# A change to a kernel

A Trainium2 kernel in raw Bass. Each change is traced through the code before it is run; then its result is given, and at the end why.

## The inputs

From the reference program:

~~~python
D_MODEL = 1024
BATCH = 1
SEQ = 512
DEPTH = 2
N_MIXERS = 2
N_RET_LAYERS = (DEPTH + 1) // 2
N_GDN_LAYERS = DEPTH // 2
RET_HEADS = 4
RET_QK_DIM = D_MODEL // RET_HEADS
RET_V_DIM = 2 * D_MODEL // RET_HEADS
RET_QK_W = RET_HEADS * RET_QK_DIM
RET_V_W = RET_HEADS * RET_V_DIM
RET_IN_W = 2 * RET_QK_W + 2 * RET_V_W
RET_CHUNK = 128
ROPE_BASE = 10000.0
GDN_HEADS = 8
GDN_K_DIM = D_MODEL // GDN_HEADS
GDN_V_DIM = D_MODEL // GDN_HEADS
GDN_QK_W = GDN_HEADS * GDN_K_DIM
GDN_V_W = GDN_HEADS * GDN_V_DIM
GDN_CONV_CH = 2 * GDN_QK_W + GDN_V_W
GDN_IN_W = GDN_CONV_CH + GDN_V_W + 2 * GDN_HEADS
GDN_CHUNK = 64
CONV_WIDTH = 4
D_FF = 4 * D_MODEL
EPS = 1e-6
kernel_name = "hybrid_retention_gated_deltanet_trunk"
_drawn_inputs = setup_inputs
def setup_inputs(seed: int = 0) -> dict:
    key = jax.random.key(seed)
    ks = jax.random.split(key, 16)
    nr, nd = N_RET_LAYERS, N_GDN_LAYERS
    nrm = jax.random.normal
    x = nrm(ks[0], (BATCH, SEQ, D_MODEL), jnp.float32)
    norm_gains = 1.0 + 0.02 * nrm(ks[1], (DEPTH, 4, D_MODEL), jnp.float32)
    ret_w_in = nrm(ks[2], (nr, D_MODEL, RET_IN_W), jnp.float32) * D_MODEL ** -0.5
    ret_gn_gain = 1.0 + 0.02 * nrm(ks[3], (nr, RET_V_W), jnp.float32)
    ret_w_out = nrm(ks[4], (nr, RET_V_W, D_MODEL), jnp.float32) * RET_V_W ** -0.5
    gdn_w_in = nrm(ks[5], (nd, D_MODEL, GDN_IN_W), jnp.float32) * D_MODEL ** -0.5
    gdn_conv_w = nrm(ks[6], (nd, CONV_WIDTH, GDN_CONV_CH), jnp.float32) * CONV_WIDTH ** -0.5
    gdn_a_log = jnp.log(jax.random.uniform(ks[7], (nd, GDN_HEADS), jnp.float32, 1.0, 16.0))
    dt = jnp.exp(jax.random.uniform(ks[8], (nd, GDN_HEADS), jnp.float32,
                                    float(np.log(1e-3)), float(np.log(1e-1))))
    gdn_dt_bias = dt + jnp.log(-jnp.expm1(-dt))
    gdn_norm_gain = 1.0 + 0.02 * nrm(ks[9], (nd, GDN_V_DIM), jnp.float32)
    gdn_w_out = nrm(ks[10], (nd, GDN_V_W, D_MODEL), jnp.float32) * GDN_V_W ** -0.5
    mlp_w_up = nrm(ks[11], (DEPTH, D_MODEL, D_FF), jnp.float32) * D_MODEL ** -0.5
    mlp_w_down = nrm(ks[12], (DEPTH, D_FF, D_MODEL), jnp.float32) * D_FF ** -0.5
    return {"x": x, "norm_gains": norm_gains,
            "ret_w_in": ret_w_in, "ret_gn_gain": ret_gn_gain, "ret_w_out": ret_w_out,
            "gdn_w_in": gdn_w_in, "gdn_conv_w": gdn_conv_w, "gdn_a_log": gdn_a_log,
            "gdn_dt_bias": gdn_dt_bias, "gdn_norm_gain": gdn_norm_gain, "gdn_w_out": gdn_w_out,
            "mlp_w_up": mlp_w_up, "mlp_w_down": mlp_w_down}
def setup_inputs(seed=0):
    import zlib
    import numpy as np
    out = dict(_drawn_inputs(seed))
    spreads = {}
    factors = {}
    for name, (base, spread) in spreads.items():
        noise = np.random.default_rng([zlib.crc32(name.encode()), seed]).standard_normal(out[name].shape)
        drawn = base * np.exp(spread * noise) if base else spread * noise
        out[name] = __import__('jax').numpy.asarray(drawn.astype(out[name].dtype))
    for name, factor in factors.items():
        out[name] = (out[name] * factor).astype(out[name].dtype)
    return out
~~~

## The kernel

This version passes the check below. Parts that the changes do not touch are left out, as marked.

~~~python
from contextlib import ExitStack
import numpy as np
import concourse.bass as bass
from concourse import mybir
F32 = mybir.dt.float32
F32R = mybir.dt.float32r
U8 = mybir.dt.uint8
BF16 = mybir.dt.bfloat16
ALU = mybir.AluOpType
ACT = mybir.ActivationFunctionType
AX = mybir.AxisListType
P = 128
D = 1024
T = 512
KT = D // P
TT = T // P
# ... lines 17 to 22 left out
CONV = 4
UNITS = GH * TT
BLOCK = 32
CK = 4
GC = 512
HALF_TILES = FF // 2 // P
def shape_constants():
    half = RQK // 2
    inv_freq = (np.float32(10000.0) ** (-np.arange(half, dtype=np.float32) / np.float32(half))).astype(np.float32)
    angle = (np.arange(T, dtype=np.float32)[None, :] * inv_freq[:, None]).astype(np.float32)
    rope = np.stack([np.cos(angle), np.sin(angle)], axis=1).astype(np.float32)
    gap = np.arange(T)[None, :] - np.arange(P)[:, None]
# ... lines 35 to 41 left out
    return {"rope": rope, "decay": decay, "square": square}
class Plan:
# ... lines 44 to 50 left out
    def tile(self, name, shape, dtype, at=None):
        size = int(np.prod(shape[1:])) * {U8: 1, BF16: 2}.get(dtype, 4)
        if at is None:
            at = self.place(size)
        return self.nc.alloc_sbuf_tensor_at(name, list(shape), dtype, offset=at)
def hybrid_trunk(nc, x, norm_gains, ret_w_in, ret_gn_gain, ret_w_out, gdn_w_in, gdn_conv_w, gdn_a_log,
                 gdn_dt_bias, gdn_norm_gain, gdn_w_out, mlp_w_up, mlp_w_down, rope_c, decay_c, square_c,
                 out):
    plan = Plan(nc)
    KB = 1024
    resid = plan.tile("resid", [P, TT, D], F32)
    act_at = plan.place(32 * KB)
    act_hi = plan.tile("act_hi", [P, KT, T], F32R, act_at)
    act_lo = plan.tile("act_lo", [P, KT, T], F32R, act_at + 16 * KB)
    w_raw = plan.tile("w_raw", [P, 2, CK, GC], F32)
    w_hi = plan.tile("w_hi", [P, 2, CK, GC], F32R)
    w_lo = plan.tile("w_lo", [P, 2, CK, GC], F32R)
    gains_at = plan.place(8 * KB)
    gains = plan.tile("gains", [P, 2, D], F32, gains_at)
# ... lines 70 to 74 left out
    SS_MIX, ROOT_MIX, SS_RES, ROOT_RES, NEWTON, RSTD_MIX, RSTD_RES, EPS_COL, SS_HALF, HALF_EPS = \
        0, 1, 2, 3, 4, 7, 8, 9, 10, 11
    eps = stat[:, EPS_COL, 0:1]
    big_at = plan.place(0)
    def big(name, shape, dtype, kb):
        made = plan.tile(name, shape, dtype, big_at + int(kb * KB))
        size = int(np.prod(shape[1:])) * {U8: 1, BF16: 2}.get(dtype, 4)
        assert big_at + int(kb * KB) + size <= nc.sbuf_usable_end
# ... lines 83 to 88 stand in the diff
    rope_tmp = big("rope_tmp", [P, 4, T], F32, 64)
    rope = big("rope", [P, 2, T], F32, 72)
    score = plan.tile("score", [P, 2, TT, T], F32, act_at)
    decay = plan.tile("decay", [P, RH, T], F32, act_at + 16 * KB)
    bn = plan.tile("bn", [P, RH * TT, 16], F32, act_at + 24 * KB)
    centred = plan.tile("centred", [P, 3, RV], F32, act_at + 26 * KB)
    BN_MEAN, BN_VAR, BN_ROOT, BN_NEWTON, BN_RSTD = 6, 7, 8, 9, 12
    y_hi = big("y_hi", [P, VT, T], F32R, 0)
    y_lo = big("y_lo", [P, VT, T], F32R, 32)
    hid_hi = big("hid_hi", [P, HALF_TILES, T], F32R, 0)
    hid_lo = big("hid_lo", [P, HALF_TILES, T], F32R, 32)
    relu = big("relu", [P, 4, T], F32, 64)
    side_hi = [big(f"side_hi{n}", [P, CK, GC], F32R, 8 * n) for n in range(4)]
    side_lo = [big(f"side_lo{n}", [P, CK, GC], F32R, 32 + 8 * n) for n in range(4)]
    HI = [w_hi[:, 0, :, :], w_hi[:, 1, :, :]] + [t[:, :, :] for t in side_hi]
    LO = [w_lo[:, 0, :, :], w_lo[:, 1, :, :]] + [t[:, :, :] for t in side_lo]
    TAIL_SLOTS = (0, 1, 0, 2)
    HEAD_SLOTS = [(0, 1, 4, 5), (0, 1, 3, 4), (0, 1, 3, 4), (0, 1, 4, 5)]
    relu_sq = big("relu_sq", [P, 4, T], F32, 72)
    gk = big("gk", [P, GH, T], F32, 0)
    gv = big("gv", [P, GH, T], F32, 16)
    gq = big("gq", [P, GH, T], F32, 32)
    gz = big("gz", [P, 2, TT, GC], F32, 48)
    neg_l_t = big("neg_l_t", [P, UNITS, P], F32, 64)
    k_tok = [plan.tile("k_tok0", [P, UNITS // 2, P], F32, gains_at), big("k_tok1", [P, UNITS // 2, P], F32, 64)]
    x_in = big("x_in", [P, GH, P], F32, 72)
    o_in = big("o_in", [P, GH, P], F32, 76)
    block_l = big("block_l", [P, BLOCK, BLOCK], F32, 56)
    block_tmp = big("block_tmp", [P, BLOCK, BLOCK], F32, 60)
    attn = big("attn", [P, UNITS, P], F32, 80)
    go_hi = big("go_hi", [P, KT, T], F32R, 0)
    go_lo = big("go_lo", [P, KT, T], F32R, 32)
    ba_hi = big("ba_hi", [P, KT, P], F32R, 32)
    ba_lo = big("ba_lo", [P, KT, P], F32R, 36)
    ba_t = big("ba_t", [P, T], F32, 56)
    ba_cols = big("ba_cols", [P, TT, 2 * GH], F32, 58)
    conv_rows = big("conv_rows", [CONV * 3 * KT, P], F32, 59)
    ba_raw = big("ba_raw", [P, KT, 2 * GH], F32, 96.25)
    col = big("col", [P, 13, UNITS], F32, 96.25)
    (BETA, G, NEG_GCUM, EXP_G, EXP_TOT, EXP_REST, SS_K, SS_Q, R_K, N_K, R_Q, S_U, S_V) = range(13)
    EXP_G_Q = SS_Q
    z_gain = big("z_gain", [P, P], F32, 97.875)
    conv_w = big("conv_w", [P, CONV, 3 * KT], F32, 98.875)
    head_rows = big("head_rows", [P, 4, GH], F32, 99.25)
    g_rows = big("g_rows", [UNITS, P], F32, 62)
# ... lines 134 to 145 left out
    on = plan.tile("on", [P, TT, 6, GH], F32, dump_at)
    tall = lambda b: b[:, :].rearrange("p (k t) -> p k t", k=4)
    count = [0, 0, 0]
    def take(groups, chunks):
        was = tuple(count)
        for n, more in enumerate((groups, groups * chunks, groups * (chunks - 1))):
            count[n] += more
        return was
    def take_mlp():
        return [(take(4, 2), take(2, 4)) for _ in range(2)]
    RET_QK, RET_V, RET_G, RET_OUT = take(4, 2), take(4, 2), take(4, 2), take(2, 4)
    MLP = [take_mlp()]
    GDN_K, GDN_V, GDN_Q, GDN_Z, GDN_OUT = (take(2, 2) for _ in range(5))
# ... lines 159 to 161 left out
    NEXT_GROUP = [0, MLP[0][0][0][0], GDN_K[0], MLP[1][0][0][0], count[0]]
    GAIN_ROWS = [(None, (0, 0)), ((0, 1), (0, 2)), ((0, 3), (1, 0)), ((1, 1), (1, 2)), ((1, 3), None)]
    GAINS_LANDED = [16, 48, 80, 112, 128]
    with ExitStack() as ctx:
        bank = [ctx.enter_context(nc.psum_tensor(f"bank{n}", [P, T], F32)) for n in range(8)]
        sems = {}
        def sem(name):
            if name not in sems:
                sems[name] = ctx.enter_context(nc.semaphore(name))
            return sems[name]
        NEAR, FAR = slice(0, P // 2), slice(P // 2, P)
        QUARTERS = [slice(n * BLOCK, (n + 1) * BLOCK) for n in range(P // BLOCK)]
        Q_BANK = (2, 3, 4, 5, 6, 7, 4, 5)
        def batch_units(batch):
            return slice(batch * UNITS // 2, (batch + 1) * UNITS // 2)
        def small_cells(i):
            return slice(i * BLOCK, (i + 1) * BLOCK)
        def pair_cells(i):
            return slice(i * 2 * BLOCK, (i + 1) * 2 * BLOCK)
# ... lines 181 to 193 left out
            def link(self, ins):
                self.n += 1
                ins.then_inc(self.sem, 1)
                self.eng.wait_ge(self.sem, self.n)
        w_landed = [sem("w_landed0"), sem("w_landed1")]
        w_high = sem("w_high")
        w_ready = sem("w_ready")
        chunk_used = sem("chunk_used")
        bank_full = sem("bank_full")
        emptied = sem("emptied")
        block = ctx.enter_context(nc.Block())
        @block.sync
        def _(sp):
            def stream(start, groups, w, chunks, col0=0):
                c0 = start[1]
                rows = w.rearrange("(k p) n -> p k n", p=P)
                def load(g, j, cols):
                    if c0 or not isinstance(g, int):
                        sp.wait_ge(w_ready, g * (2 * chunks) + 2 * (c0 + j - 1))
# ... lines 213 to 223 stand in the diff
            def stream_mlp(layer):
                for half, (up, down) in enumerate(MLP[layer]):
                    stream(up, 4, mlp_w_up[layer], 2, half * FF // 2)
                    stream(down, 2, mlp_w_down[layer, half * FF // 2:(half + 1) * FF // 2, :], 4)
            stream(RET_QK, 12, ret_w_in[0], 2)
            stream(RET_OUT, 2, ret_w_out[0], 4)
            sp.dma_start(ba_raw[:, :, :], gdn_w_in[0].rearrange("(k p) n -> p k n", p=P)[:, :, 4 * D:GDN_IN])\
# ... lines 231 to 236 left out
            for m in range(TT):
                sp.wait_ge(sem("residual_low"), 3 * TT + m + 1)
                sp.dma_start(out[0, m * P:(m + 1) * P, 0:GC], resid[:, m, 0:GC]).then_inc(sem("stored"), 16)
                sp.wait_ge(sem("residual_done"), 3 * TT + m + 1)
                sp.dma_start(out[0, m * P:(m + 1) * P, GC:D], resid[:, m, GC:D]).then_inc(sem("stored"), 16)
            sp.wait_ge(sem("stored"), 16 * 2 * TT)
        @block.gpsimd
        def _(pool):
            def low_part(raw, before, slot, pieces=1):
                for half in range(2):
                    pool.wait_ge(w_high, before + (half + 1))
# ... lines 248 to 254 stand in the diff
                with pool.Fori(first // 2, last // 2) as i:
# ... lines 256 to 262 stand in the diff
                    low_side(c + j, HEAD_SLOTS[b][j])
            def norm_share(b):
                for m in range(2):
                    if b:
                        pool.wait_ge(sem("residual_done"), TT * (b - 1) + m + 1)
                        pool.wait_ge(sem("acts_transposed"), TT * (b - 1) + m + 3)
                    else:
                        pool.wait_ge(sem(f"x_landed{m}"), 16)
                    pool.wait_ge(sem("gains_landed"), GAINS_LANDED[b])
# ... lines 272 to 277 stand in the diff
            for n in range(RH * TT):
                h, m = n // TT, n % TT
                pool.wait_ge(sem("y_centred"), n + 1)
                y = gate[:, m, h * RV:(h + 1) * RV]
                nc.gpsimd.tensor_tensor(y, y, centred[:, n % 3, :], ALU.mult).then_inc(sem("y_gated"), 1)
            low_parts(RET_OUT[1] + 2, FIRST_CHUNK[1] - 2)
# ... lines 284 to 326 left out
            low_part(0, 2 * GDN_OUT[1], 0)
            pool.wait_ge(emptied, 4 * GDN_OUT[0])
# ... lines 329 to 333 left out
            low_part(1, 2 * GDN_OUT[1] + 2, 1)
# ... lines 335 to 353 left out
        def _(pe):
# ... lines 355 to 358 left out
            def part(c, j, parity, chunks, m, features_out, a_hi, a_lo, tokens=slice(0, T), fresh=False, slot=None):
                hi, lo = HI[j % 2 if slot is None else slot], LO[j % 2 if slot is None else slot]
                mm = slice(m * P, (m + 1) * P)
                dst = bank[4 * parity + m][:, tokens] if features_out else bank[4 * parity + m][:, :]
                for kt in range(CK):
                    if fresh and kt % (CK // 2) == 0:
                        pe.wait_ge(w_ready, c * 2 + (2 * j + 1 + kt // (CK // 2)))
                    k = j * CK + kt
                    ends = (k == 0, k == chunks * CK - 1)
                    if features_out:
                        done = three(dst, hi[:, kt, mm], lo[:, kt, mm], a_hi[:, k, tokens], a_lo[:, k, tokens], *ends)
                    else:
                        done = three(dst, a_hi[:, k, mm], a_lo[:, k, mm], hi[:, kt, :], lo[:, kt, :], *ends)
                return done
            def group(c, parity, chunks, features_out, a_hi, a_lo, aside={}, tiles=None):
                for j in range(chunks):
                    if tiles is not None:
                        pe.wait_ge(tiles[0], tiles[1] + CK * (j + 1))
                    for m in range(4):
                        done = part(c, j, parity, chunks, m, features_out, a_hi, a_lo, fresh=m == 0)
                        if j == chunks - 1:
                            done.then_inc(bank_full, 1)
                        elif m == 3:
# ... lines 382 to 384 left out
            def turn_tile(b, m):
                if b and m < 2:
                    pe.wait_ge(emptied, 4 * (NEXT_GROUP[b] - 1))
                pe.wait_ge(sem("normed"), TT * b + m + 1)
# ... lines 389 to 392 left out
                for k in range(KT):
                    done = pe.transpose(turned(m, k), normed[:, m % 2, k * P:(k + 1) * P], ident)
                done.then_inc(sem("acts_transposed"), 1)
            def last_group(norm, start, a_hi, a_lo):
                g0, c0, _ = start
                c = c0 + 2
                pe.wait_ge(emptied, 4 * g0)
                for m, j in ((0, 0), (1, 0), (0, 1), (1, 1), (2, 0), (3, 0), (2, 1), (3, 1)):
# ... lines 401 to 405 left out
                    elif m == 3:
                        done.then_inc(chunk_used, 1)
            def tail(norm, start, a_hi, a_lo):
                g0, c0, _ = start
                c = c0 + 4
                def one(m, j):
                    done = part(c, j, 1, 4, m, False, a_hi, a_lo, fresh=m == 0, slot=TAIL_SLOTS[j])
                    if j == 3:
                        done.then_inc(bank_full, 1)
                    elif m == 3:
                        done.then_inc(chunk_used, 1)
                pe.wait_ge(emptied, 4 * g0)
# ... lines 418 to 433 left out
            def groups(start, n, chunks, features_out, a_hi, a_lo):
                g0, c0, _ = start
                if g0:
                    pe.wait_ge(emptied, 4 * (g0 - 1))
                def pair(i):
                    group(i * (2 * chunks) + c0, 0, chunks, features_out, a_hi, a_lo)
                    if g0 or i:
                        pe.wait_ge(emptied, i * 8 + 4 * g0)
                    group(i * (2 * chunks) + (c0 + chunks), 1, chunks, features_out, a_hi, a_lo)
                if n == 2 or not g0:
                    for i in range(n // 2):
                        if i:
                            pe.wait_ge(emptied, i * 8 + 4 * (g0 - 1))
                        pair(i)
                    return
# ... lines 449 to 454 stand in the diff
                early, late = slice(0, 2 * P), slice(2 * P, T)
# ... lines 456 to 465 stand in the diff
                if b:
                    pe.wait_ge(emptied, 4 * NEXT_GROUP[b])
                for j in range(2):
                    for m in range(4):
                        part(c + 2, j, 1, 2, m, True, act_hi, act_lo, early, fresh=m == 0, slot=slots[2 + j])
                    if j == 0:
# ... lines 472 to 475 left out
                for g in range(2):
                    for j in range(2):
                        for m in range(4):
                            done = part(c + 2 * g, j, g, 2, m, True, act_hi, act_lo, late, slot=slots[2 * g + j])
# ... lines 480 to 485 left out
            def rest(start, n):
                g0, c0, _ = start
                for i in range(2, n):
                    pe.wait_ge(emptied, 4 * (g0 + i - 1))
                    group(c0 + 2 * i, i % 2, 2, True, act_hi, act_lo)
            def retention():
                pe.wait_ge(emptied, 4 * (RET_OUT[0] - 1))
                pe.wait_ge(sem("roped"), KT)
                def scores(h):
                    for i in range(TT):
                        if h:
                            pe.wait_ge(sem("decayed"), TT * (h - 1) + i + 1)
                        for d in range(2):
                            done = pe.matmul(bank[i][:, 0:T - i * P], qk_t[:, KT + 2 * h + d, i * P:(i + 1) * P],
                                             qk_t[:, 2 * h + d, i * P:T], start=d == 0, stop=d == 1)
                        done.then_inc(sem("scored"), 1)
                scores(0)
                for h in range(RH):
                    if h + 1 < RH:
                        scores(h + 1)
                    pe.wait_ge(emptied, 4 * RET_OUT[0])
# ... lines 507 to 530 left out
            def first_ret_out():
                turns = {(0, 0): (6, 8), (0, 2): (8, 12), (1, 0): (12, 16)}
                for j in range(4):
                    for m in range(TT):
# ... lines 535 to 538 left out
                        elif m == 3:
# ... lines 540 to 542 left out
            def mlp(layer):
                for half, (up, down) in enumerate(MLP[layer]):
                    if half:
                        groups(up, 4, 2, True, act_hi, act_lo)
# ... lines 547 to 549 left out
                    g0, c0, _ = down
                    pe.wait_ge(emptied, 4 * (g0 - 1))
                    group(c0, 0, 4, False, hid_hi, hid_lo, tiles=(sem("hid_low"), HALF_TILES * (2 * layer + half)))
                    if half:
                        tail(2 * layer + 2, down, hid_hi, hid_lo)
                    else:
                        pe.wait_ge(emptied, 4 * g0)
# ... lines 557 to 559 left out
            def drained(gi):
# ... lines 561 to 567 left out
                if gi == 5:
                    pe.wait_ge(sem("kq_squared"), 2 * GH)
                    pe.wait_ge(emptied, 4 * GDN_Z[0])
# ... lines 571 to 574 left out
            def turn_k(first):
                pe.wait_ge(emptied, 4 * GDN_V[0])
# ... lines 577 to 583 left out
            def turn_q(first):
                pe.wait_ge(emptied, 4 * GDN_Z[0])
# ... lines 586 to 590 left out
            def turn_v(first):
                pe.wait_ge(emptied, 4 * (GDN_Q[0] + 1))
# ... lines 593 to 609 left out
            def q_products(first, last):
                for h in range(first, last):
                    if h >= 6:
                        pe.wait_ge(sem("unit_scaled"), h - 3)
                    elif h >= 2:
                        pe.wait_ge(emptied, 4 * (GDN_OUT[0] - 1) + h - 1)
                    products(h, Q_BANK[h], gq).then_inc(sem("unit_prods"), 1)
            def triangles(first):
# ... lines 618 to 620 left out
                for i in range(2):
                    if first % 4 == 0:
                        pe.wait_ge(emptied, 4 * (g - 1) + 2 * i + 2)
                    b = (0 if first < 4 else 4) + 2 * i
                    products(first + i, b + 1, gk).then_inc(sem("tri_prods"), 1)
            def delta_projections():
                g0, c0, _ = GDN_K
                def beta_a():
                    pe.wait_ge(sem("ba_low"), 1)
                    for half in range(2):
                        tokens = slice(2 * half * P, 2 * (half + 1) * P)
# ... lines 632 to 635 left out
                def small_ones():
# ... lines 637 to 641 left out
                    rows = CONV * 3 * KT
# ... lines 643 to 646 left out
                for gi, (start, features_out, aside) in enumerate((
# ... lines 648 to 654 left out
                    pe.wait_ge(emptied, 4 * (start[0] + p - 1))
                    drained(gi)
                    group(start[1] + 2 * p, p, 2, features_out, act_hi, act_lo, aside)
            def delta_rule():
# ... lines 659 to 729 left out
                def cols(r):
                    return slice(r * P, (r + 1) * P)
# ... lines 732 to 804 left out
            def first_gdn_out():
                c = GDN_OUT[1]
                for m, j in ((0, 0), (1, 0), (2, 0), (0, 1), (3, 0), (1, 1), (2, 1), (3, 1)):
                    if m >= 2:
                        pe.wait_ge(sem("o_out"), 2 * TT)
                    pe.wait_ge(sem("o_low"), 2 * TT if m == 3 else 2 * (m + 1))
                    if (m, j) == (0, 1):
                        turn_out(TT - 1)
                    done = part(c, j, 0, 2, m, False, go_hi, go_lo, fresh=m == 0)
                    if j:
# ... lines 815 to 820 stand in the diff
            groups(RET_V, 8, 2, False, act_hi, act_lo)
            retention()
            first_ret_out()
            tail(1, RET_OUT, y_hi, y_lo)
            mlp(0)
            delta_projections()
            delta_rule()
            first_gdn_out()
            last_group(3, GDN_OUT, go_hi, go_lo)
            mlp(1)
        @block.scalar
        def _(act):
            chain = Chain(act, "act_step")
# ... lines 834 to 848 stand in the diff
                    else:
                        act.wait_ge(chunk_used, i * (chunks - 1) + (u0 + j - 1))
                    high(j % 2)
            def empty(start, i, p, m, dst, func=ACT.Copy):
                act.wait_ge(bank_full, i * 4 + (4 * start[0] + m + 1))
                act.activation(dst, bank[4 * p + m][:, :], func).then_inc(emptied, 1)
            def load_gains(b):
                for n, row in enumerate(GAIN_ROWS[b]):
                    if row is not None:
                        act.dma_start(gains[:, n, :], norm_gains[row[0], row[1], :].partition_broadcast(P))\
                            .then_inc(sem("gains_landed"), 16)
# ... lines 860 to 864 left out
            def tail_splits(start):
                g0, c0, u0 = start
                act.wait_ge(chunk_used, u0 + 3 + 1)
                split_one(c0 + 4 + 2, TAIL_SLOTS[2])
                split_one(c0 + 4 + 3, TAIL_SLOTS[3])
            def half_squares(b):
                for m in range(TT):
                    act.wait_ge(emptied, 4 * (NEXT_GROUP[b] - 2) + m + 1)
                    act.activation(dump[:, 0:GC], mix[:, m, 0:GC], ACT.Square, accum_out=stat[:, SS_HALF, m:m + 1])\
                        .then_inc(sem("half_squared"), 1)
                    act.wait_ge(sem("half_squared"), TT * (b - 1) + m + 1)
            def mix_root(b, m):
                if b == 0:
                    return
                act.wait_ge(emptied, 4 * (NEXT_GROUP[b] - 1) + m + 1)
                sum_squares(mix[:, m, GC:2 * GC], m, SS_MIX)
                act.wait_ge(sem("half_eps_made"), TT * b)
                root(m, SS_MIX, ROOT_MIX, stat[:, HALF_EPS, m:m + 1], "mix_rooted")
            def resid_root(b, m):
                if b:
                    act.wait_ge(sem("residual_done"), TT * (b - 1) + m + 1)
                else:
                    act.wait_ge(sem(f"x_landed{m}"), 16)
                sum_squares(resid[:, m, :], m, SS_RES)
                root(m, SS_RES, ROOT_RES, eps, "resid_rooted")
            def norm_share(b, m):
                act.wait_ge(sem("share_gained"), 2 * b + m + 1)
                act.wait_ge(sem("rstd_made"), TT * b + m + 1)
                share = normed[:, m, GC:2 * GC]
                act.activation(share, share, ACT.Copy, scale=stat[:, RSTD_RES, m:m + 1])\
                    .then_inc(sem("normed_share"), 1)
            def high_acts(b, m):
                act.wait_ge(sem("acts_transposed"), TT * b + m + 1)
                for first, n, src in turned_pieces(m):
                    done = act.activation(act_hi[:, first:first + n, m * P:(m + 1) * P], src, ACT.Copy)
                    if (first + n) % 4 == 0:
                        done.then_inc(sem("act_high"), 1)
            def head_splits(b, first, last):
                c = FIRST_CHUNK[b]
                for j in range(first, last):
                    split_one(c + j, HEAD_SLOTS[b][j])
            def third_split(start):
                g0, c0, u0 = start
                act.wait_ge(chunk_used, u0 + 1)
                split_one(c0 + 4, 0)
            def norms(b, ready):
# ... lines 911 to 913 left out
                if b:
                    norm_share(b, 0)
                    resid_root(b, 1)
                else:
                    resid_root(b, 1)
                    norm_share(b, 0)
# ... lines 920 to 928 stand in the diff
                head_splits(b, 1, 2)
                mix_root(b, 3)
                resid_root(b, 2)
                if b == 2:
                    act.wait_ge(bank_full, 4 * NEXT_GROUP[b])
                head_splits(b, 2, 3)
                resid_root(b, 3)
# ... lines 936 to 947 stand in the diff
                .then_inc(sem("gn_gain_landed"), 16)
            third_split(RET_QK)
            for i in range(4):
                if i == 1:
                    act.wait_ge(bank_full, 4)
                    split_one(5, 1)
                elif i:
# ... lines 955 to 957 left out
            with act.Fori(0, 2) as i2:
                for p in range(2):
                    i = i2 * 2 + p
                    splits(RET_V, i, 2)
                    for m in range(4):
                        empty(RET_V, i, p, m, v_tm[:, m, bass.ds(i * GC, GC)])
            act.wait_ge(sem("roped"), KT)
            with act.Fori(0, 2) as i2:
                for p in range(2):
                    i = i2 * 2 + p
                    splits(RET_G, i, 2)
                    for m in range(4):
                        empty(RET_G, i, p, m, gate[:, m, bass.ds(i * GC, GC)], ACT.Silu)
            act.dma_start(decay[:, :, :], decay_c).then_inc(sem("decay_landed"), 16)
            act.wait_ge(sem("gate_gained"), 4 * TT)
            load_gains(1)
# ... lines 974 to 982 left out
            def scale_y(n):
# ... lines 984 to 987 left out
                act.activation(y, y, ACT.Copy, scale=bn[:, n, BN_RSTD:BN_RSTD + 1]).then_inc(sem("y_scaled"), 1)
            def high_y(first, last):
                for n in range(first, last):
                    h, m = n // TT, n % TT
                    act.wait_ge(sem("y_transposed"), n + 1)
                    act.activation(y_hi[:, 4 * h:4 * h + 4, m * P:(m + 1) * P], tall(y_bank(n)), ACT.Copy)\
# ... lines 994 to 1007 left out
            def mlp(layer):
                def up_group(i, p):
                    if half or isinstance(i, int) and i > 2:
                        splits(up, i, 2)
                    elif i == 1:
                        act.wait_ge(bank_full, 4 * up[0] + 4)
                        split_one(up[1] + 5, 1)
                    elif i == 2:
# ... lines 1016 to 1019 left out
                for half, (up, down) in enumerate(MLP[layer]):
                    if half:
                        with act.Fori(0, 2) as i2:
# ... lines 1023 to 1029 left out
                    if half == 0:
                        for m in range(TT):
                            empty(down, 0, 0, m, mix[:, m, 0:GC])
# ... lines 1033 to 1043 left out
            act.wait_ge(sem("normed"), 2 * TT)
# ... lines 1045 to 1049 left out
            act.dma_start(z_gain[:, :], gdn_norm_gain[0].partition_broadcast(P)).then_inc(sem("rows_landed"), 16)
            act.dma_start(head_rows[:, 0, :], gdn_dt_bias[0].partition_broadcast(P)).then_inc(sem("rows_landed"), 16)
            act.dma_start(head_rows[:, 1, :], gdn_a_log[0].partition_broadcast(P)).then_inc(sem("rows_landed"), 16)
            act.wait_ge(sem("ba_cleared"), 1)
            act.wait_ge(sem("ba_landed"), 16)
            act.activation(ba_hi[:, :, 0:2 * GH], ba_raw[:, :, :], ACT.Copy).then_inc(sem("ba_high"), 1)
# ... lines 1056 to 1067 left out
            def silu(gi):
                for m in range(4):
                    act.wait_ge(emptied, 4 * (order[gi // 2][0][0] + gi % 2) + m + 1)
# ... lines 1071 to 1104 left out
            for gi in range(8):
# ... lines 1106 to 1111 left out
                elif gi == 0:
# ... lines 1113 to 1116 left out
                    rows = CONV * 3 * KT
                    act.activation(conv_w[:, :, :].rearrange("p j k -> p (j k)"), bank[5][:, 2 * P:2 * P + rows],
                                   ACT.Copy).then_inc(sem("small_out"), 1)
# ... lines 1120 to 1141 left out
                if gi == 2:
                    act.wait_ge(sem("g_summed"), 1)
                    act.activation(g_rows[:, :], bank[7][0:UNITS, P:2 * P], ACT.Copy).then_inc(sem("g_rows_out"), 1)
# ... lines 1145 to 1153 left out
                if gi == 2:
                    act.wait_ge(sem("g_kept"), 16)
                    act.dma_start(attn[:, :, :].rearrange("p u t -> p (u t)"),
                                  g_spread.rearrange("u t -> (u t)").partition_broadcast(P)).then_inc(sem("g_spread"), 16)
# ... lines 1158 to 1208 left out
            def high_out(n):
                act.wait_ge(sem("o_turned"), n + 1)
                for half in range(2):
                    act.activation(go_hi[:, 4 * half:4 * half + 4, n * P:(n + 1) * P], tall(bank[4 + half]),
                                   ACT.Copy).then_inc(sem("o_high"), 1)
# ... lines 1214 to 1224 left out
            def scaled_heads(dst, b, q, n, column, done):
                for r in range(4):
                    h = 4 * q + r
                    u = h * TT + n
                    last = act.activation(dst[:, h, :], bank[b][:, r * P:(r + 1) * P], ACT.Copy,
# ... lines 1230 to 1245 left out
            load_gains(3)
# ... lines 1247 to 1252 left out
            act.wait_ge(sem("normed"), 4 * TT)
            act.wait_ge(sem("normed_share"), 8)
            load_gains(4)
            mlp(1)
        @block.vector
        def _(dve):
            chain = Chain(dve, "dve_step")
            link = chain.link
            def inv_root(x, root, temp, out_, scale=1.0, add=EPS, sign=1):
                t = [temp(n) for n in range(3)]
                dve.tensor_scalar(t[0], x, scale, add, ALU.mult, ALU.add)
                link(dve.reciprocal(t[1], root))
                if x.shape[-1] == 1:
                    link(dve.tensor_scalar(t[2], t[0], t[1], t[1], ALU.mult, ALU.mult))
                    link(dve.tensor_scalar(t[2], t[2], -0.5 * sign, 1.5 * sign, ALU.mult, ALU.add))
# ... lines 1268 to 1270 left out
                link(dve.tensor_scalar(t[2], t[2], -0.5, 1.5, ALU.mult, ALU.add))
                return dve.tensor_tensor(out_, t[1], t[2], ALU.mult)
            def col_of(n, m):
                return stat[:, n, m:m + 1]
            def first_half(b, more):
                g0 = NEXT_GROUP[b] - 2
                dve.wait_ge(sem("gains_landed"), GAINS_LANDED[b])
                dve.wait_ge(emptied, 4 * g0)
                for m in range(TT):
                    take_out(b, 0, m, more)
                for m in range(TT):
                    dve.wait_ge(sem("half_squared"), TT * (b - 1) + m + 1)
                    dve.tensor_scalar(col_of(HALF_EPS, m), col_of(SS_HALF, m), 1.0 / D, EPS, ALU.mult, ALU.add)\
                        .then_inc(sem("half_eps_made"), 1)
                    dve.tensor_tensor(mix[:, m, 0:GC], mix[:, m, 0:GC], gains[:, 0, 0:GC], ALU.mult)\
                        .then_inc(sem("half_gained"), 1)
            def take_out(b, p, m, more):
                dve.wait_ge(bank_full, 4 * (NEXT_GROUP[b] - 2 + p) + m + 1)
                dst = mix[:, m, p * GC:(p + 1) * GC]
                if more:
                    dve.tensor_tensor(dst, dst, bank[4 * p + m][:, :], ALU.add).then_inc(emptied, 1)
                else:
                    dve.tensor_copy(dst, bank[4 * p + m][:, :]).then_inc(emptied, 1)
            def mix_rstd(b, m):
                dve.wait_ge(sem("mix_rooted"), TT * (b - 1) + m + 1)
                link(inv_root(col_of(SS_MIX, m), col_of(ROOT_MIX, m), lambda n: col_of(NEWTON + n, m),
                              col_of(RSTD_MIX, m), 1.0 / D, col_of(HALF_EPS, m)))
            def add_mix(b, m):
                dve.wait_ge(sem("half_gained"), TT * b)
                low, high = slice(0, GC), slice(GC, 2 * GC)
                dve.scalar_tensor_tensor(resid[:, m, low], mix[:, m, low], col_of(RSTD_MIX, m), resid[:, m, low],
                                         ALU.mult, ALU.add).then_inc(sem("residual_low"), 1)
                link(dve.scalar_tensor_tensor(mix[:, m, high], mix[:, m, high], col_of(RSTD_MIX, m), gains[:, 0, high],
                                              ALU.mult, ALU.mult))
                dve.tensor_tensor(resid[:, m, high], resid[:, m, high], mix[:, m, high], ALU.add)\
                    .then_inc(sem("residual_done"), 1)
            def norm_tile(b, m):
                if b:
                    dve.wait_ge(sem("residual_done"), TT * (b - 1) + m + 1)
                dve.wait_ge(sem("resid_rooted"), TT * b + m + 1)
                inv_root(col_of(SS_RES, m), col_of(ROOT_RES, m), lambda n: col_of(NEWTON + n, m),
                         col_of(RSTD_RES, m), 1.0 / D).then_inc(sem("rstd_made"), 1)
                dve.wait_ge(sem("rstd_made"), TT * b + m + 1)
                if m >= 2:
# ... lines 1315 to 1323 stand in the diff
                        dve.wait_ge(sem("act_high"), 2 * (TT * b + m) + first // 4 + 1)
                    where = (slice(None), slice(first, first + n), slice(m * P, (m + 1) * P))
                    done = dve.tensor_tensor(act_lo[where], src, act_hi[where].bitcast(F32), ALU.subtract)
# ... lines 1327 to 1359 stand in the diff
            dve.wait_ge(sem("rope_landed"), 16)
            cos, sin = rope[:, 0, :], rope[:, 1, :]
            for n in range(KT):
                dve.wait_ge(emptied, 2 * n + 2)
                x1, x2 = qk_t[:, 2 * n, :], qk_t[:, 2 * n + 1, :]
                dve.tensor_tensor(rope_tmp[:, 0, :], x1, cos, ALU.mult)
# ... lines 1366 to 1369 left out
                dve.tensor_tensor(x2, rope_tmp[:, 2, :], rope_tmp[:, 3, :], ALU.add).then_inc(sem("roped"), 1)
                dve.wait_ge(sem("roped"), n + 1)
            dve.wait_ge(sem("gn_gain_landed"), 16)
            with dve.Fori(0, 4) as i:
                for m in range(TT):
                    dve.wait_ge(emptied, i * 4 + (4 * RET_G[0] + m + 1))
                    g = gate[:, m, bass.ds(i * GC, GC)]
                    dve.tensor_tensor(g, g, gains[:, :, :].rearrange("p a n -> p (a n)")[:, bass.ds(i * GC, GC)],
# ... lines 1378 to 1380 left out
            def decayed(h):
                for i in range(TT):
# ... lines 1383 to 1385 left out
                    dve.tensor_tensor(score[:, h % 2, i, i * P:T], bank[i][:, 0:T - i * P],
                                      decay[:, h, 0:T - i * P], ALU.mult).then_inc(sem("decayed"), 1)
# ... lines 1388 to 1392 left out
            def low_y(first, last):
                for n in range(first, last):
                    h, m = n // TT, n % TT
                    dve.wait_ge(sem("y_high"), n + 1)
                    where = (slice(None), slice(4 * h, 4 * h + 4), slice(m * P, (m + 1) * P))
# ... lines 1398 to 1414 left out
            def mlp(layer):
                for half, (up, down) in enumerate(MLP[layer]):
                    base = HALF_TILES * (2 * layer + half)
                    with dve.Fori(0, 4) as i:
                        for m in range(4):
                            dve.wait_ge(emptied, i * 4 + (4 * up[0] + m + 1))
# ... lines 1421 to 1448 left out
            def columns_between():
                dve.wait_ge(sem("cols_b"), 2)
                dve.tensor_scalar(ct[:, 5, :], ct[:, 3, :], 1.0, None, ALU.add).then_inc(sem("cols_c"), 1)
# ... lines 1452 to 1472 left out
            def convolve(gi):
                start, dest, tile0 = order[gi // 2]
                p = gi % 2
                for m in range(4):
# ... lines 1477 to 1484 left out
                    step.then_inc(emptied, 1)
# ... lines 1486 to 1686 left out
~~~

## The check

Each version is built for the chip and then run in the instruction-level simulator with its race detector on. The run must end, and the outputs must be finite and agree with the reference within bounds. A version can fail by a data race, a semaphore race, a deadlock, NaN or inf, wrong values, a read of memory that it has not written, or a refusal by the build. The simulator fills memory that was never written with NaN and refuses most reads of bytes that still belong to an earlier tile. The race detector takes semaphore waits and drains, with what follows from them, as order. Queue order serves between TensorE's matmuls and transposes, except in the row-tile case below; on another engine it does not order a compute instruction's write after an earlier compute instruction's read, whatever the distance. It also counts as data races, when nothing orders them, two engines on one PSUM bank and 32-partition quadrant, reads included; two matmuls from different row tiles of one tiling mode into one bank and quadrant; and two Pool instructions in which different Q7 cores both read or both write the same 16 partitions, the cores being counted from each operand's start partition. A wait on an engine's compute instruction covers its earlier compute instructions. Most reads of SBUF or PSUM bytes last written under another tensor's name are refused, padding included.

## Change 1, to the kernel above

~~~diff
--- before.py
+++ after.py
@@ -83,6 +83,9 @@
         return made
     normed = big("normed", [P, 2, D], F32, 64)
     mix = big("mix", [P, TT, D], F32, 80)
+    warm = big("warm", [P, P + T], BF16, 0)
+    raw_side = [big(f"raw_side{n}", [P, CK, GC], F32, 80 + 8 * n) for n in range(2)]
+    RAW = [w_raw[:, 0, :, :], w_raw[:, 1, :, :]] + [t[:, :, :] for t in raw_side]
     qk_t = big("qk_t", [P, 2 * KT, T], F32, 0)
     v_tm = big("v_tm", [P, TT, 2 * D], F32, 32)
     gate = big("gate", [P, TT, 2 * D], F32, 64)
@@ -213,11 +216,17 @@
                     sp.dma_start(w_raw[:, j % 2, :, :], rows[:, j * CK:(j + 1) * CK, cols])\
                         .then_inc(w_landed[j % 2], 16)
                 if c0 == 0:
+                    sp.dma_start(resid[:, 0, :], x[0, 0:P, :]).then_inc(sem("x_landed0"), 16)
+                    sp.dma_start(gains[:, 1, :], norm_gains[0, 0, :].partition_broadcast(P))\
+                        .then_inc(sem("gains_landed"), 16)
+                    load(0, 0, slice(col0, col0 + GC))
+                    load(0, 1, slice(col0, col0 + GC))
+                    for m in (2, 3):
+                        sp.dma_start(resid[:, m, :], x[0, m * P:(m + 1) * P, :]).then_inc(sem(f"x_landed{m}"), 16)
                     for j in range(2):
-                        for m in (2 * j, 2 * j + 1):
-                            sp.dma_start(resid[:, m, :], x[0, m * P:(m + 1) * P, :]).then_inc(sem(f"x_landed{m}"), 16)
-                        load(0, j, slice(col0, col0 + GC))
-                with sp.Fori(0 if c0 else 1, groups) as g:
+                        sp.dma_start(raw_side[j][:, :, :], rows[:, j * CK:(j + 1) * CK, GC:2 * GC])\
+                            .then_inc(sem(f"side_landed{j}"), 16)
+                with sp.Fori(0 if c0 else 2, groups) as g:
                     cols = bass.ds(sp.snap(g * GC + col0), GC)
                     for j in range(chunks):
                         load(g, j, cols)
@@ -248,7 +257,7 @@
                     for n in range(pieces):
                         k = half * CK // 2 + n
                         kt = slice(k, k + CK // 2 // pieces)
-                        done = nc.gpsimd.tensor_tensor(LO[slot][:, kt, :], w_raw[:, raw, kt, :],
+                        done = nc.gpsimd.tensor_tensor(LO[slot][:, kt, :], RAW[raw][:, kt, :],
                                                        HI[slot][:, kt, :].bitcast(F32), ALU.subtract)
                     done.then_inc(w_ready, 1)
             def low_parts(first, last):
@@ -256,7 +265,7 @@
                     for s in range(2):
                         low_part(s, i * 4 + 2 * s, s)
             def low_side(c, slot, pieces=1):
-                low_part(c % 2, 2 * c, slot, pieces)
+                low_part(c if c < 4 else c % 2, 2 * c, slot, pieces)
             def low_head(b):
                 c = FIRST_CHUNK[b]
                 for j in (0, 1, 2, 3):
@@ -272,6 +281,7 @@
                     share = normed[:, m, GC:2 * GC]
                     nc.gpsimd.tensor_tensor(share, resid[:, m, GC:2 * GC], gains[:, 1, GC:2 * GC], ALU.mult)\
                         .then_inc(sem("share_gained"), 1)
+            pool.memset(warm[:, :], 0.0).then_inc(sem("warm_cleared"), 1)
             norm_share(0)
             low_head(0)
             low_parts(4, RET_OUT[1] + 2)
@@ -449,6 +459,24 @@
                 with pe.Fori(0, n // 2) as i:
                     pair(i)
                     pe.wait_ge(emptied, i * 8 + 4 * (g0 + 1))
+            def warm_up(n):
+                for _ in range(n):
+                    pe.matmul(bank[7][:, :], warm[:, 0:P], warm[:, P:P + T], start=True, stop=True)
+            def first_chunk(tokens):
+                hi, lo = HI[0], LO[0]
+                for m in range(4):
+                    mm = slice(m * P, (m + 1) * P)
+                    for kt in range(CK):
+                        if m == 0 and kt % (CK // 2) == 0:
+                            pe.wait_ge(w_high, kt // (CK // 2) + 1)
+                        pe.matmul(bank[m][:, tokens], hi[:, kt, mm], act_hi[:, kt, tokens], start=kt == 0, stop=False)
+                        pe.matmul(bank[m][:, tokens], hi[:, kt, mm], act_lo[:, kt, tokens], start=False, stop=False)
+                for m in range(4):
+                    mm = slice(m * P, (m + 1) * P)
+                    for kt in range(CK):
+                        if m == 0 and kt % (CK // 2) == 0:
+                            pe.wait_ge(w_ready, kt // (CK // 2) + 1)
+                        pe.matmul(bank[m][:, tokens], lo[:, kt, mm], act_hi[:, kt, tokens], start=False, stop=False)
             def begin(b, between=None, within=None):
                 c = FIRST_CHUNK[b]
                 slots = HEAD_SLOTS[b]
@@ -456,10 +484,14 @@
                 if b == 0:
                     turn_tile(b, 0)
                     turn_tile(b, 1)
+                    warm_up(8)
                 elif b == 3:
                     turn_tile(b, 1)
                 pe.wait_ge(sem("act_low"), 2 * (TT * b + 2))
                 for j in range(2):
+                    if b == 0 and j == 0:
+                        first_chunk(early)
+                        continue
                     for m in range(4):
                         part(c, j, 0, 2, m, True, act_hi, act_lo, early, fresh=m == 0, slot=slots[j])
                 turn_tile(b, 2)
@@ -815,6 +847,8 @@
                         done.then_inc(bank_full, 1)
                     elif m == 3:
                         done.then_inc(chunk_used, 1)
+            pe.wait_ge(sem("warm_cleared"), 1)
+            warm_up(26)
             pe.wait_ge(sem("const_landed"), 16)
             begin(0)
             rest(RET_QK, 4)
@@ -834,15 +868,18 @@
             def high(raw, slot=None):
                 for half in range(2):
                     kt = slice(half * CK // 2, (half + 1) * CK // 2)
-                    act.activation(HI[raw if slot is None else slot][:, kt, :], w_raw[:, raw, kt, :], ACT.Copy)\
+                    act.activation(HI[raw if slot is None else slot][:, kt, :], RAW[raw][:, kt, :], ACT.Copy)\
                         .then_inc(w_high, 1)
             def split_one(c, slot):
-                act.wait_ge(w_landed[c % 2], 16 * (c // 2 + 1))
-                high(c % 2, slot)
+                if c in (2, 3):
+                    act.wait_ge(sem(f"side_landed{c - 2}"), 16)
+                else:
+                    act.wait_ge(w_landed[c % 2], 16 * max(c // 2, 1))
+                high(c if c < 4 else c % 2, slot)
             def splits(start, i, chunks, first=1, last=None):
                 g0, c0, u0 = start
                 for j in range(first, (last or chunks) + 1):
-                    act.wait_ge(w_landed[j % 2], i * (8 * chunks) + 16 * ((c0 + j) // 2 + 1))
+                    act.wait_ge(w_landed[j % 2], i * (8 * chunks) + 16 * ((c0 + j) // 2))
                     if j == 1:
                         if g0 or not isinstance(i, int) or i:
                             act.wait_ge(bank_full, i * 4 + 4 * g0)
@@ -920,9 +957,16 @@
                 norm_share(b, 1)
                 if b:
                     act.wait_ge(chunk_used, ready)
-                head_splits(b, 0, 1)
-                high_acts(b, 0)
-                high_acts(b, 1)
+                if b:
+                    head_splits(b, 0, 1)
+                    high_acts(b, 0)
+                    high_acts(b, 1)
+                else:
+                    act.wait_ge(w_landed[0], 16)
+                    for m in range(2):
+                        high_acts(0, m)
+                        kt = slice(m * CK // 2, (m + 1) * CK // 2)
+                        act.activation(HI[0][:, kt, :], w_raw[:, 0, kt, :], ACT.Copy).then_inc(w_high, 1)
                 mix_root(b, 2)
                 if b == 3:
                     act.wait_ge(bank_full, 4 * NEXT_GROUP[b])
@@ -936,12 +980,12 @@
                 head_splits(b, 3, 4)
                 high_acts(b, 2)
                 high_acts(b, 3)
-            load_gains(0)
+            act.dma_start(resid[:, 1, :], x[0, P:2 * P, :]).then_inc(sem("x_landed1"), 16)
             act.dma_start(square[:, :, :], square_c).then_inc(sem("const_landed"), 16)
-            act.dma_start(rope[:, :, :], rope_c).then_inc(sem("rope_landed"), 16)
             act.wait_ge(sem("eps_set"), 1)
             chain.link(act.activation(stat[:, ROOT_MIX, 0:1], eps, ACT.Sqrt))
             norms(0, 0)
+            act.dma_start(rope[:, :, :], rope_c).then_inc(sem("rope_landed"), 16)
             act.wait_ge(sem("normed"), TT)
             act.wait_ge(sem("normed_share"), 2)
             act.dma_start(gains[:, :, :].rearrange("p a n -> p (a n)"), ret_gn_gain[0].partition_broadcast(P))\
@@ -1315,9 +1359,23 @@
                     dve.wait_ge(sem("acts_transposed"), TT * b + m - 1)
                 elif b:
                     dve.wait_ge(sem("acts_transposed"), TT * (b - 1) + m + 3)
+                if b == 0:
+                    dve.wait_ge(sem("gains_landed"), GAINS_LANDED[0])
                 cols = slice(0, GC if m < 2 else D)
                 dve.scalar_tensor_tensor(normed[:, m % 2, cols], resid[:, m, cols], col_of(RSTD_RES, m),
                                          gains[:, 1, cols], ALU.mult, ALU.mult).then_inc(sem("normed"), 1)
+            def last_tile(m):
+                low, high = slice(0, GC), slice(GC, 2 * GC)
+                take_out(4, 1, m, True)
+                dve.wait_ge(emptied, 4 * (NEXT_GROUP[4] - 1) + m + 1)
+                gained = normed[:, m % 2, high]
+                link(dve.tensor_tensor(gained, mix[:, m, high], gains[:, 0, high], ALU.mult))
+                mix_rstd(4, m)
+                dve.wait_ge(sem("half_gained"), TT * 4)
+                dve.scalar_tensor_tensor(resid[:, m, low], mix[:, m, low], col_of(RSTD_MIX, m), resid[:, m, low],
+                                         ALU.mult, ALU.add).then_inc(sem("residual_low"), 1)
+                dve.scalar_tensor_tensor(resid[:, m, high], gained, col_of(RSTD_MIX, m), resid[:, m, high],
+                                         ALU.mult, ALU.add).then_inc(sem("residual_done"), 1)
             def low_acts(b, m):
                 for first, n, src in turned_pieces(m):
                     if first % 4 == 0:
@@ -1327,33 +1385,33 @@
                     if (first + n) % 4 == 0:
                         done.then_inc(sem("act_low"), 1)
             def norms(b, more=False):
-                if b == 0:
-                    dve.wait_ge(sem("gains_landed"), GAINS_LANDED[0])
-                else:
+                if b == 4:
+                    for m in range(TT):
+                        last_tile(m)
+                elif b:
                     take_out(b, 1, 0, more)
                     mix_rstd(b, 0)
                     take_out(b, 1, 1, more)
                     add_mix(b, 0)
                     mix_rstd(b, 1)
                     add_mix(b, 1)
-                if b < 4:
-                    norm_tile(b, 0)
-                    norm_tile(b, 1)
+                if b == 4:
+                    return
+                norm_tile(b, 0)
+                norm_tile(b, 1)
                 if b:
                     take_out(b, 1, 2, more)
-                if b < 4:
-                    low_acts(b, 0)
-                    low_acts(b, 1)
+                low_acts(b, 0)
+                low_acts(b, 1)
                 if b:
                     take_out(b, 1, 3, more)
                     for m in (2, 3):
                         mix_rstd(b, m)
                         add_mix(b, m)
-                if b < 4:
-                    norm_tile(b, 2)
-                    norm_tile(b, 3)
-                    low_acts(b, 2)
-                    low_acts(b, 3)
+                norm_tile(b, 2)
+                norm_tile(b, 3)
+                low_acts(b, 2)
+                low_acts(b, 3)
             dve.memset(stat[:, :, :], EPS).then_inc(sem("eps_set"), 1)
             dve.wait_ge(sem("eps_set"), 1)
             norms(0)
~~~

### Trace

1. Hunks in order.
   - `warm` (BF16 [128,640], 1280 B at big 0), `raw_side0/1` (8 KiB each at big 80 and 88), `RAW` list.
   - SP start: x tiles 0, 2, 3, `gains` row 1, chunks 0 and 1 into `w_raw`, chunks 2 and 3 into `raw_side`; the loop starts at group 2; `side_landed0/1`.
   - Pool: `RAW[raw]` as source, `low_side` index, `warm.memset` with `warm_cleared`.
   - PE: `warm_up` on bank 7, `first_chunk` on banks 0 to 3, used in `begin(0)`.
   - ACT: `high`, `split_one`, `splits` counts, chunk 0 split interleaved with `high_acts`, x tile 1 DMA, `rope` DMA moved.
   - DVE: gains wait moved into `norm_tile`, new `last_tile` for b = 4, `norms` rearranged.

2. Space. `raw_side` ends at big 96, the end of `mix` and `gate`, so no growth. Could an early scratch lie in 80 to 96? `half_squares` reads `mix` while writing `dump`, and `mix` is exactly 80 to 96, so `dump` is elsewhere; `stat`, `gains` and the identity also live beside `mix`. `normed` is 64 to 72 and `rope` 72 to 76. Head slots (0,1,4,5) put side tiles at 16 to 32 and 48 to 64. No early overlap.

3. `raw_side` later becomes `gate`. The first `gate` write follows RET_QK and RET_V. Chunk 2 and 3 readers are ACT `high` and Pool `low_part`; Pool's `w_ready` is awaited by PE before the group 1 `bank_full`, which ACT awaits. The reads precede the overwrite. Bytes are written and read as `raw_side`, after `side_landed` reaches 16.

4. `w_landed` counts. Slot 0 receives chunks 0, 4, 6: 16, 32, 48. `split_one` waits `16 * max(c // 2, 1)`: c=0 gives 16, c=1 gives 16, c=4 and 5 give 32. `splits` for RET_QK, i=2, j=2 (chunk 6) gives 2*16 + 16*1 = 48. At a later start c0=8, i=0, j=1, chunk 9 is the fourth landing on slot 1 (1, 5, 7, 9): 64 = 16*(9//2). Each agrees. The left-out callers at 955 to 957 are not readable, but a call through `splits` takes this count.

5. Reuse of `w_raw`. The first loop trip g=2, j=0 waits `w_ready` 8-2=6, so chunks 0 to 2 are lowered; j=1 waits 8. Chunk 0 was read by ACT (`w_high`, awaited by Pool) and Pool. Does waiting on chunk 2 close a cycle? Its raw DMA is issued before the loop, so no. g=3, j=0 waits 10, after chunk 4; g=11, j=1 waits 44, after chunk 21, the previous owner of slot 1. One DMA is in flight per `w_landed` semaphore, which keeps the full-count rule of the Trainium skill's DMA page.

6. Pool. `low_part(c if c < 4 else c % 2, 2 * c, ...)`: c=2 reads `RAW[2]`, waits `w_high` 5 and 6. ACT emits chunks 0, 1, 2, 3 in that order: `w_high` 2, 4, 6, 8. Agrees. `low_parts(4,...)` starts at i=2 with before 8. Memset and subtractions start at partition 0, so each core keeps its own partitions.

7. Warm-up. PE waits `warm_cleared` before the first read; the operands are BF16 from SBUF, 128 by 512 into one fp32 bank, legal. `qk_t` later covers big 0; ACT writes it after `bank_full` of group 0, issued by PE after both warm-ups, so those reads are covered. `side_hi0` is not in HEAD_SLOTS[0].

8. Does `warm_up(8)` destroy turned tiles 0 and 1 in bank 7, or collide with their readers? The definition of `turned` is left out. For b≥1, DVE's `take_out(b, 1, 3, more)` empties bank 7 after `low_acts(b, 1)`, and `turn_tile` for m<2 waits only `4 * (NEXT_GROUP[b] - 1)`, which covers banks 0 to 3. Tiles 0 and 1 therefore cannot use bank 7, and the printed calls `turned(m, k)` and `turned_pieces(m)` carry no b. The later group 1 matmul in bank 7 begins with its start flag, which per the Trainium skill's PSUM page clears the bits, so the zeros do not matter.

9. `first_chunk(early)` follows `act_low` 4, so tiles 0 and 1 have been read out of PSUM and both act halves exist. It waits `w_high` 1, 2 for the hi halves and `w_ready` 1, 2 for lo. Start is true only at kt=0's first product; all others add. The three products hi·hi, hi·lo, lo·hi are present for 4 kt and 4 m. Nothing starts those banks between them, and chunk 1 has k=4..7 with start false and stop at 7. The `continue` skips only the `part` calls; `turn_tile(b, 2)` follows outside.

10. ACT norms(0): waits `w_landed[0]` 16, then `high_acts(0,0)`, half 0, `high_acts(0,1)`, half 1. `acts_transposed` 1 and 2 come from `turn_tile` before PE's wait on `act_low`. Could ACT and PE wait on each other? PE's early group needs chunks 0 and 1, which ACT splits before `high_acts(0, 2)`. Closes. `w_high` still gets two increments for chunk 0.

11. Inputs. x1 comes from the ACT queue with its own semaphore; `gains_landed` gets 16 from SP, awaited by Pool and by DVE in `norm_tile`; `load_gains(1)` follows `gate_gained`, long after 16 was consumed, reaching 48. The gain overwrite by `ret_gn_gain` still waits `normed` 4 and `normed_share` 2. `rope` is issued after ACT's norms; its DVE wait follows DVE's norms(0), which does not need `rope`. No cycle.

12. `last_tile`. `take_out(4, 1, m, True)` increments `emptied` to 4*(N-1)+m+1, the value then awaited, ordering `mix` high for the read. ACT's `mix_root` also reads `mix`; both only read. `gained` is in `normed` (64 to 72), last used as `relu`; the relu-to-hid chain is ahead of `hid_low`, the down matmuls and `bank_full`. `link` orders write before read.

13. For m=2, `gained` rewrites half 0, read by m=0's last instruction. Is that ordered, since DVE queue order alone does not serve? At m=1 DVE waits `emptied` from its own `take_out`, issued after that read; a wait covers earlier instructions. Closed; m=3 likewise through m=2.

14. Arithmetic: (mix·gain)·rstd + resid equals the old product. `half_gained` 16 orders the low half. `residual_low` and `residual_done` still rise by one per m in order, reaching 16 for SP's stores. `mix_rstd(4, m)` needs `mix_rooted` 12+m+1, which ACT's `mix_root` gives after that same `emptied`. The other b paths keep their order.

15. Forecast: no fault found. The riskiest new access is the warm-up write to bank 7 between tile transposes and their readers; `take_out(b, 1, 3, more)` after `low_acts(b, 1)` closes it. The remaining doubt is in left-out lines that may count `w_landed` or chunks 2 and 3 themselves. A pass is expected.

Verdict before the run: it passes the check (chance of passing: 87 in 100).

### Result

The version passed the check. It also gave the right result on a Trainium2 chip.

## Why change 1 passed

A near version failed with a semaphore race:

~~~text
SemaphoreRace: Activation (I-8017) waits for semaphore $100 w_landed0 >= 16, which can be met by SP (I-131) (incremented it to 16) and also by SP (I-135) (incremented it to 32): on hardware the wait may pass after either.
~~~

From that version to this one:

~~~diff
--- before.py
+++ after.py
@@ -226,5 +226,5 @@
                     for j in range(2):
                         sp.dma_start(raw_side[j][:, :, :], rows[:, j * CK:(j + 1) * CK, GC:2 * GC])\
-                            .then_inc(w_landed[j], 16)
+                            .then_inc(sem(f"side_landed{j}"), 16)
                 with sp.Fori(0 if c0 else 2, groups) as g:
                     cols = bass.ds(sp.snap(g * GC + col0), GC)
@@ -872,10 +872,13 @@
                         .then_inc(w_high, 1)
             def split_one(c, slot):
-                act.wait_ge(w_landed[c % 2], 16 * (c // 2 + 1))
+                if c in (2, 3):
+                    act.wait_ge(sem(f"side_landed{c - 2}"), 16)
+                else:
+                    act.wait_ge(w_landed[c % 2], 16 * max(c // 2, 1))
                 high(c if c < 4 else c % 2, slot)
             def splits(start, i, chunks, first=1, last=None):
                 g0, c0, u0 = start
                 for j in range(first, (last or chunks) + 1):
-                    act.wait_ge(w_landed[j % 2], i * (8 * chunks) + 16 * ((c0 + j) // 2 + 1))
+                    act.wait_ge(w_landed[j % 2], i * (8 * chunks) + 16 * ((c0 + j) // 2))
                     if j == 1:
                         if g0 or not isinstance(i, int) or i:
~~~

The likeliest break was the landing count. Chunks 0 to 3 are now fetched before the loop without a wait between them, so chunks 0 and 2 are in flight together, as are 1 and 3.

`.then_inc(sem(f"side_landed{j}"), 16)` keeps this right. `w_landed[0]` counts chunks 0, 4, 6 and so on, without chunk 2: 16, 32, 48. Chunk 4 is loaded after `w_ready` 6, which follows the split of chunk 0 and so its landing wait. The counts match: `act.wait_ge(w_landed[0], 16)` in `norms` waits for chunk 0, `16 * max(c // 2, 1)` gives 32 for chunk 4, and `splits` gives 48 for chunk 6.

The near version put the `raw_side` loads on `w_landed[j]`. Its message says `w_landed0 >= 16` can be met by SP I-131 or I-135; these are the loads of chunks 0 and 2, the first two that increment `w_landed[0]` in SP's order. ACT could then read `w_raw` before chunk 0 had landed. The deciding rule is in the message. The Trainium skill's DMA page agrees: two DMAs in flight sharing one semaphore can fill each other's count, so it advises one semaphore per in-flight slot. That page reports stale reads of this kind on trn2; the near version on a chip is not run.

The trace in hindsight. The forecast was right. Steps 4 and 5 decided it, with step 3's `side_landed` wait: recounted, they give 16, 32, 48 on `w_landed[0]`, 64 for chunk 9, and `w_ready` waits of 6, 8, 10 and 44. Step 8 inferred the turned banks without the definition of `turned`; step 12 leaned on the left-out relu-to-hid lines; step 4 left lines 955 to 957 unread. The simulator pass settles these three doubts for the checker, and the chip run gave the right result.

To carry over. When a change prefetches more DMAs without a wait between them, check that each increment a wait does not count is ordered after that wait or after the increments it counts, and recount every later wait on a semaphore that lost or gained a load.
